# A change to a kernel

A Trainium2 kernel in raw Bass. Each change is traced through the code before it is run; then its result is given, and at the end why.

## The inputs

From the reference program:

~~~python
D_MODEL = 1024
BATCH = 1
SEQ = 1024
DEPTH = 1
DEC_BATCH = 8
DEC_SEQ = 1
PAST_LEN = 1024
PAGE_SIZE = 128
GLA_HEADS = 4
GLA_DK = D_MODEL // 16
GLA_DV = D_MODEL // 8
GLA_RANK = 16
GLA_TAU = 16.0
GLA_CHUNK = 16
DIFF_HEADS = 4
DIFF_HEAD_DIM = D_MODEL // 16
DIFF_V_DIM = 2 * DIFF_HEAD_DIM
Q_BLOCK = 128
GLA_QK = GLA_HEADS * GLA_DK
GLA_V = GLA_HEADS * GLA_DV
DIFF_QK = DIFF_HEADS * 2 * DIFF_HEAD_DIM
DIFF_V = DIFF_HEADS * DIFF_V_DIM
D_IN = 2 * GLA_QK + 2 * GLA_V + GLA_RANK + 2 * DIFF_QK + DIFF_V
D_MIX = GLA_V + DIFF_V
N_GROUPS = 4
EXPERTS_PER_GROUP = 4
N_EXPERTS = N_GROUPS * EXPERTS_PER_GROUP
EXPERT_FF = D_MODEL // 4
TOP_K_IN_GROUP = 2
EPS = 1e-6
kernel_name = 'hymba_gla_diffattn_hier_moe_step'
_drawn_inputs = setup_inputs
def setup_inputs(seed: int = 0) -> dict:
    key = jax.random.key(seed)
    ks = jax.random.split(key, 32)
    n_pages = PAST_LEN // PAGE_SIZE
    n_used = DEC_BATCH * n_pages
    n_pool = n_used + max(1, n_used // 4)
    def nrm(k, shape, scale):
        return jax.random.normal(k, shape, jnp.float32) * scale
    return {
        'x_prompt': nrm(ks[0], (BATCH, SEQ, D_MODEL), 1.0),
        'x_sample': nrm(ks[1], (DEC_BATCH, DEC_SEQ, D_MODEL), 1.0),
        'cache_k': nrm(ks[2], (DEPTH, n_pool, PAGE_SIZE, DIFF_HEADS, 2 * DIFF_HEAD_DIM), 1.0),
        'cache_v': nrm(ks[3], (DEPTH, n_pool, PAGE_SIZE, DIFF_HEADS, DIFF_V_DIM), 1.0),
        'state_gla': nrm(ks[4], (DEPTH, DEC_BATCH, GLA_HEADS, GLA_DK, GLA_DV), 1.0),
        'page_table': jax.random.permutation(ks[5], n_pool)[:n_used].reshape(DEC_BATCH, n_pages).astype(jnp.int32),
        'norm1_g': 1.0 + nrm(ks[6], (DEPTH, D_MODEL), 0.05),
        'w_in': nrm(ks[7], (DEPTH, D_MODEL, D_IN), D_MODEL ** -0.5),
        'w_a2': nrm(ks[8], (DEPTH, GLA_RANK, GLA_QK), GLA_RANK ** -0.5),
        'b_a': nrm(ks[9], (DEPTH, GLA_QK), 0.1),
        'gla_norm_g': 1.0 + nrm(ks[10], (DEPTH, GLA_DV), 0.05),
        'lambda_q1': nrm(ks[11], (DEPTH, DIFF_HEAD_DIM), 0.1),
        'lambda_k1': nrm(ks[12], (DEPTH, DIFF_HEAD_DIM), 0.1),
        'lambda_q2': nrm(ks[13], (DEPTH, DIFF_HEAD_DIM), 0.1),
        'lambda_k2': nrm(ks[14], (DEPTH, DIFF_HEAD_DIM), 0.1),
        'diff_norm_g': 1.0 + nrm(ks[15], (DEPTH, DIFF_V_DIM), 0.05),
        'w_out': nrm(ks[16], (DEPTH, D_MIX, D_MODEL), D_MIX ** -0.5),
        'norm2_g': 1.0 + nrm(ks[17], (DEPTH, D_MODEL), 0.05),
        'w_router_g': nrm(ks[18], (DEPTH, D_MODEL, N_GROUPS), D_MODEL ** -0.5),
        'b_router_g': nrm(ks[19], (DEPTH, N_GROUPS), 0.01),
        'w_router_e': nrm(ks[20], (DEPTH, N_GROUPS, D_MODEL, EXPERTS_PER_GROUP), D_MODEL ** -0.5),
        'b_router_e': nrm(ks[21], (DEPTH, N_GROUPS, EXPERTS_PER_GROUP), 0.01),
        'w_gate': nrm(ks[22], (DEPTH, N_EXPERTS, D_MODEL, EXPERT_FF), D_MODEL ** -0.5),
        'w_up': nrm(ks[23], (DEPTH, N_EXPERTS, D_MODEL, EXPERT_FF), D_MODEL ** -0.5),
        'w_down': nrm(ks[24], (DEPTH, N_EXPERTS, EXPERT_FF, D_MODEL), EXPERT_FF ** -0.5),
        'norm_f_g': 1.0 + nrm(ks[25], (D_MODEL,), 0.05),
    }
def setup_inputs(seed=0):
    import zlib
    import numpy as np
    out = dict(_drawn_inputs(seed))
    spreads = {}
    factors = {'b_router_g': 4.384, 'b_router_e': 5.61}
    for name, (base, spread) in spreads.items():
        noise = np.random.default_rng([zlib.crc32(name.encode()), seed]).standard_normal(out[name].shape)
        drawn = base * np.exp(spread * noise) if base else spread * noise
        out[name] = __import__('jax').numpy.asarray(drawn.astype(out[name].dtype))
    for name, factor in factors.items():
        out[name] = (out[name] * factor).astype(out[name].dtype)
    return out
~~~

## The kernel

This version passes the check below. Parts that the changes do not touch are left out, as marked.

~~~python
import math
from contextlib import ExitStack
import concourse.bass as bass
from concourse import mybir
F32 = mybir.dt.float32
F16 = mybir.dt.float16
I32 = mybir.dt.int32
ALU = mybir.AluOpType
ACT = mybir.ActivationFunctionType
AX = mybir.AxisListType.X
P = 128
D = 1024
KC = D // P
SEQ = 1024
NB = 8
T = SEQ + NB
NT = SEQ // P
H = 4
DK, DV = 64, 128
# ... lines 20 to 23 left out
CH = 344
# ... lines 25 to 30 left out
SC = 64.0
ISC2 = 1.0 / (SC * SC)
EPS = 1e-6
# ... lines 34 to 37 left out
DQ, GQK, CODE, GV, GR, DKG, DVG = range(7)
GROUPS = [("T", 1552, 512), ("T", 0, 512), ("T", 1536, RANK), ("N", 512, 512), ("N", 1024, 512),
          ("T", 2064, 512), ("N", 2576, 512)]
HALVES = []
for g, (_, c0, w) in enumerate(GROUPS):
# ... lines 43 to 51 left out
    for g, (kind, _, w) in enumerate(GROUPS):
# ... lines 53 to 59 left out
UNITS = proj_units()
UNIT_AT = {u: i for i, u in enumerate(UNITS)}
UNITS_TO = [sum(1 for u in UNITS if u[0] <= g) for g in range(len(GROUPS))]
DEC = {n: i + 1 for i, n in enumerate(("max", "exp_in", "sums", "masked", "new_in", "out1", "out2", "weights",
                                       "normed"))}
DEC_AT = 4
# ... lines 66 to 79 left out
    bank, nth, had = [], [], [0] * PB
    for u, (g, t, _) in enumerate(UNITS):
# ... lines 82 to 86 left out
BANK, NTH = unit_banks()
def build(nc, I, O):
    ctx = ExitStack()
    with ctx:
# ... lines 91 to 94 left out
        ps = ctx.enter_context(nc.psum_tensor("ps", [P, 8, 512], F32))
        hT_reg = sb("hT_reg", [P, 8 * T])
        mix_reg = sb("mix_reg", [P, 8 * T])
        w_reg = sb("w_reg", [P, 2 * 2048 + 2 * 4096])
# ... lines 99 to 104 left out
        stage = [w_reg[:, 2048 * s:2048 * (s + 1)] for s in range(2)]
# ... lines 106 to 144 left out
        junk = sb("junk", [P, D])
        ss = sb("ss", [P, 40])
        rst = sb("rst", [P, 40])
# ... lines 148 to 162 left out
        rinv = sb("rinv", [P, 3, H, 2])
# ... lines 164 to 187 left out
        zer16 = sb("zer16", [P, P], F16)
        identb = sb("identb", [P, P], F16)
        maskb = sb("maskb", [P, P], F16)
        xr = hT_reg[:, 0:2048].rearrange("p (s d) -> p s d", s=2)
        h2 = hT_reg[:, 2048:4096].rearrange("p (s d) -> p s d", s=2)
# ... lines 193 to 200 stand in the diff
        br = sb("br", [P, NG + NE])
        lg = sb("lg", [P, 9, NG + NE])
        gates = sb("gates", [P, 2, 9])
# ... lines 204 to 211 left out
        mst = [w_reg[:, 6144 * i:6144 * (i + 1)] for i in range(2)]
        gate = [kv[:, t // 4, 512 * (t % 4):512 * (t % 4) + 512] if t < NT else junk[:, 512:1024]
                for t in range(NT + 1)]
        f16 = lambda ap: ap.bitcast(F16)
# ... lines 216 to 219 left out
        egh, egl, euh, eul = [[f16(gu[i][j]).rearrange("p (k f) -> p k f", k=KC) for i in range(2)]
                              for j in range(4)]
        edh, edl = [[f16(gu[i][j]).rearrange("p (k f) -> p k f", k=2) for i in range(2)] for j in (4, 5)]
        xg = hT_reg[:, 0:4096].bitcast(F16).rearrange("p (s g c) -> p s g c", s=2, g=2)
        xT = hT_reg[:, 4096:4096 + 2 * KC * CAP].bitcast(F16).rearrange("p (s l k t) -> p s l k t", s=2, l=2, k=KC)
        yb = kv
        eg = junk[:, 0:2 * CAP]
        hid = junk[:, 2 * CAP:4 * CAP]
        hidh = gt[:, 0, 0:2 * CAP].bitcast(F16).rearrange("p (s f t) -> p s f t", s=2, f=2)
        hidl = gt[:, 1, 0:2 * CAP].bitcast(F16).rearrange("p (s f t) -> p s f t", s=2, f=2)
# ... lines 230 to 233 left out
        yg = [(w_reg[:, 2048 * t:2048 * (t + 1)] if t < 6 else mix_reg[:, 2048 * (t - 6):2048 * (t - 5)]).rearrange(
# ... lines 235 to 246 left out
        s_ms = sem("mean_squares")
        s_rs = sem("rstds")
# ... lines 249 to 254 left out
        s_wl = sem("w_lo")
        s_mm = sem("proj_unit")
# ... lines 257 to 300 left out
        s_wTe = sem("probs_transposed_read")
        s_pv = sem("attn_out")
        s_dsq = sem("attn_squares")
# ... lines 304 to 306 left out
        s_wo = [sem(f"w_out_stage{i}") for i in range(2)]
        s_woh = sem("w_out_hi")
        s_wol = sem("w_out_lo")
# ... lines 310 to 364 left out
        qd = nc.dram_tensor("q_scratch", [NB, 512], F32, kind="Internal").ap()
        h2d = nc.dram_tensor("h2_scratch", [T, 2 * D], F16, kind="Internal").ap()
        yd = nc.dram_tensor("y_scratch", [NE * CAP, D], F32, kind="Internal").ap()
        od = nc.dram_tensor("overflow_scratch", [NOV * P, D], F32, kind="Internal").ap()
        ck = I["cache_k"][0].rearrange("n p h e -> n p (h e)")
        cv = I["cache_v"][0].rearrange("n p h e -> n p (h e)")
        n_pool = I["cache_k"].shape[1]
        w_o = I["w_out"][0].rearrange("(k p) n -> p k n", p=P)
        UN = NT * H
# ... lines 374 to 380 stand in the diff
        def score_bank(u, m):
            return 2 * (u % 2) + m if u < 16 else 2 * m
        def scores(u, m):
# ... lines 384 to 386 left out
        REQ = [("d", i) for i in range(NT)] + [("x", t) for t in range(DEC_AT + 1)] + [("dec", 0)] \
            + [("x", t) for t in range(DEC_AT + 1, NT + 1)] \
            + [("f", t) for t in range(NT + 1)]
        def rcol(kind, t):
            if kind == "d":
                return slice(0, P), slice(4 * t, 4 * t + 4)
            if kind == "dec":
                return slice(0, NB), slice(36, 40)
            c = {"x": 0, "f": 16}[kind] + t
            return slice(0, rows(t)), slice(c, c + 1)
# ... lines 397 to 405 left out
        r_m, r_s, r_pt, r_mi, r_m1, r_m2, dd, r_tokv, r_valid = [work(9) for _ in range(9)]
        eg4, r_cand, ohg, r_le, oh1, oh2 = [work(9, 4) for _ in range(6)]
# ... lines 408 to 411 left out
        r_ne, r_oc, r_inc, r_ost = [work(16) for _ in range(4)]
# ... lines 413 to 433 left out
        def w_slot(sl, n):
            g, _, wd, off = HALVES[n]
# ... lines 436 to 449 left out
        def mix_hi(act, n, t, half):
            r = rows(t)
            act.wait_ge(s_mT, n + 1)
            act.activation(mixh[:, 4 * half:4 * half + 4, span(t)],
                           ps[:, 4 + n % 2, 0:4 * r].rearrange("p (k t) -> p k t", k=4),
                           ACT.Copy).then_inc(s_mh, 1)
        def mix_lo(dve, n, t, half):
# ... lines 457 to 459 left out
            dve.tensor_tensor(mixl[:, ks, span(t)],
                              ps[:, 4 + n % 2, 0:4 * r].rearrange("p (k t) -> p k t", k=4),
                              mixh[:, ks, span(t)], ALU.subtract).then_inc(s_ml, 1)
        def attn_hi_on(act, i):
            act.wait_ge(s_mT, MIXED + i + 1)
            act.activation(mixh[:, 4:8, span(i)], ps[:, 6 + i % 2, :].rearrange("p (k t) -> p k t", k=4),
                           ACT.Copy).then_inc(s_mh, 1)
        def attn_lo_on(dve, i):
            dve.wait_ge(s_mh, MIXED + i + 1)
            dve.tensor_tensor(mixl[:, 4:8, span(i)], ps[:, 6 + i % 2, :].rearrange("p (k t) -> p k t", k=4),
                              mixh[:, 4:8, span(i)], ALU.subtract).then_inc(s_ml, 1)
# ... lines 471 to 487 left out
        def _(sp):
            def load_x(t):
                sp.dma_start(xt(t), x_p[t] if t < NT else x_s).then_inc(s_x[X_SEM[t][0]], 16)
            def load_half(n):
                if n >= 2:
                    sp.wait_ge(s_wl, n - 1)
                _, c0, wd, _ = HALVES[n]
# ... lines 495 to 547 left out
            for n in range(HALVES_TO[DKG], HALVES_TO[DVG]):
                load_half(n)
            sp.wait_ge(s_sn, NB)
# ... lines 551 to 558 stand in the diff
                    sp.wait_ge(s_ks, 2)
                else:
                    sp.wait_ge(s_mx, NT + 1)
                for j in range(4):
                    i = NPG * (4 * (k // NPG) + j) + k % NPG
# ... lines 564 to 583 stand in the diff
            for t in range(-2, NT + 1):
                if t + 2 <= NT:
                    if t >= 0:
# ... lines 587 to 622 left out
            def overflow():
                sp.wait_ge(s_ovv, 1)
                for j in range(NOV):
                    sp.dma_start(od[P * j:P * j + P], junk[:]).then_inc(s_ovy, 16)
# ... lines 627 to 646 left out
        def _(pool):
# ... lines 648 to 670 left out
            for t in range(NT + 1):
                r = rows(t)
                pool.wait_ge(s_ms, t + 1)
                pool.tensor_tensor(rst[0:r, t:t + 1], rst[0:r, t:t + 1], neghalf[0:r, 0:1],
                                   ALU.pow).then_inc(s_rs, 1)
# ... lines 676 to 689 left out
            for t in range(NT + 1):
# ... lines 691 to 696 left out
                pool.tensor_tensor(g4, g4, glag[0:r].unsqueeze(1).to_broadcast([r, H, DV]), ALU.mult).then_inc(s_gs, 1)
# ... lines 698 to 700 left out
            pool.wait_ge(s_ms, NT + 2)
            pool.tensor_tensor(rst[:, 0:32], rst[:, 0:32], neghalf[:, 0:32], ALU.pow).then_inc(s_rs, 1)
            pool.wait_ge(s_ms, NT + 3)
            pool.tensor_tensor(rst[0:NB, 32:36], rst[0:NB, 32:36], neghalf[0:NB, 32:36],
                               ALU.pow).then_inc(s_rs, 1)
            def power(kind, t):
                pool.wait_ge(s_ms, NT + 3 + REQ.index((kind, t)) + 1)
                pr, cr = rcol(kind, t)
                pool.tensor_tensor(rst[pr, cr], rst[pr, cr], neghalf[pr, cr], ALU.pow).then_inc(s_rs, 1)
# ... lines 710 to 724 left out
            def split_first(done, s, part):
                dst, src, hi = expert_parts(s, 1)[part]
                pool.tensor_tensor(dst, src, hi, ALU.subtract).then_inc(done, 1)
# ... lines 728 to 779 left out
        def _(act):
# ... lines 781 to 787 left out
            def x_square(t):
# ... lines 789 to 792 left out
                act.activation(junk[0:r, :], xt(t)[0:r], ACT.Square, accum_out=ss[0:r, t:t + 1]).then_inc(s_ss, 1)
            def split_w(n):
                g = HALVES[n][0]
                if g >= 2:
                    act.wait_ge(s_mm, UNITS_TO[g - 2])
                act.wait_ge(s_w[n % 2], 16 * (n // 2 + 1))
                act.activation(w_slot(slot_h, n), w_stage(n), ACT.Copy, scale=SC).then_inc(s_wh, 1)
# ... lines 800 to 802 left out
            def h_hi(t):
                r = rows(t)
                for b in range(2):
                    bank = 4 + 2 * (t % 2) + b
                    act.wait_ge(s_xT, t + 1)
                    act.activation(hTh[:, 4 * b:4 * b + 4, span(t)],
                                   ps[:, bank, 0:4 * r].rearrange("p (k t) -> p k t", k=4),
                                   ACT.Copy).then_inc(s_hh, 1)
            def read_proj(g, blk, j, out, in_, scale, **kw):
                u = UNIT_AT[(g, blk, j)]
                act.wait_ge(s_mm, u + 1)
                return act.activation(out, in_, ACT.Copy, scale=scale, **kw), u
            def read_hi(u):
                g, blk, j = UNITS[u]
                act.wait_ge(s_mm, u + 1)
                act.activation((qdh if g == DQ else kdh)[:, blk, CH * j:CH * (j + 1)], ps[:, BANK[u], 0:CH], ACT.Copy,
                               scale=SC * ISC2).then_inc(s_hi, 1)
            def plain_read(u):
                g, blk, j = UNITS[u]
                act.wait_ge(s_mm, u + 1)
                act.activation(*plain_target(g, blk, j), ACT.Copy,
                               scale=plain_scale(g, blk)).then_inc(s_ev[BANK[u]], 1)
            def plain_reads(g, first=0):
                for u, (gg, _, _) in enumerate(UNITS):
                    if gg == g and u >= first and u % 2 == 0:
                        plain_read(u)
# ... lines 829 to 850 left out
            act.activation(qn, ps[0:NB, 4, :], ACT.Copy, scale=1.0 / SC).then_inc(s_knr, 1)
# ... lines 852 to 861 left out
            act.activation(dsc, dsc, ACT.Exp, scale=DK ** -0.5).then_inc(s_deca, 1)
            squares = [NT + 1]
            def out_square(r, t, h):
                act.wait_ge(s_ss, squares[0])
                act.activation(junk[0:r, 0:DV], gv[0:r, t, DV * h:DV * h + DV], ACT.Square,
                               accum_out=ss[0:r, H * t + h:H * t + h + 1]).then_inc(s_ss, 1)
# ... lines 868 to 872 left out
            def gate_read(t):
                r = rows(t)
                u = UNIT_AT[(GR, t, 0)]
                act.wait_ge(s_mm, u + 1)
# ... lines 877 to 882 left out
                act.activation(gate[t][0:r], ps[0:r, BANK[u], :], ACT.Copy, scale=ISC2).then_inc(s_ev[BANK[u]], 1)
                act.wait_ge(s_ev[BANK[u]], NTH[u])
                link(act.activation(gt[0:r, t % 2], gt[0:r, t % 2], ACT.Ln, bias=1.0))
                act.activation(gt[0:r, t % 2], gt[0:r, t % 2], ACT.Exp, scale=-1.0).then_inc(s_ge, 1)
            for p in range(2):
# ... lines 888 to 894 left out
                for i, buf in enumerate((ea, ek, eb, ed)):
                    act.wait_ge(s_arg, 4 * p + i + 1)
                    act.activation(buf, buf, ACT.Exp, scale=1.0 / TAU).then_inc(s_exp, 1)
                    if i == 1:
                        gate_read(4 * p + 1)
                act.activation(es, bc, ACT.Exp, scale=1.0 / TAU).then_inc(s_exp, 1)
                gate_read(4 * p + 2)
                gate_read(4 * p + 3)
                for c in range(NT + 1):
                    if c < NT:
# ... lines 905 to 908 left out
                        act.activation(kdn[:, n % 2], ps[:, 2, 0:P], ACT.Copy).then_inc(s_kdn, 1)
                    if c >= 1:
                        n = p * NT + c - 1
                        act.wait_ge(s_o, n + 1)
                        act.activation(gv[:, c - 1, 256 * p:256 * p + 256], ps[:, 6 + n % 2, 0:256],
                                       ACT.Copy).then_inc(s_oev, 1)
                    if c >= 2:
                        out_squares(p, c - 2)
                if p == 1:
                    split_group(DKG)
# ... lines 919 to 921 left out
            for i in range(12):
                read_hi(UNIT_AT[(DKG, 0, 0)] + i)
                if i == 2:
                    act.wait_ge(s_ks, 2)
                    act.activation(gv[0:NB, NT, :], ps[0:NB, 4, :], ACT.Copy).then_inc(s_osr, 1)
                    act.wait_ge(s_osr, 1)
                    for h in range(H):
                        out_square(NB, NT, h)
                if 3 <= i:
# ... lines 931 to 939 stand in the diff
                act.wait_ge(s_kn, t + 2)
                if t >= 4:
                    act.wait_ge(s_kout[t % 4], 16 * (t // 4))
                act.activation(knat[0:r, t % 4], ps[0:r, 4 + (t + 1) % 2, :], ACT.Copy,
                               scale=1.0 / SC).then_inc(s_knr, 1)
                act.wait_ge(s_knr, t + 2)
                dst = O["k_prompt"][0, 0, t * P:(t + 1) * P].rearrange("p h e -> p (h e)") if t < NT \
                    else O["k_sample"][0, :, 0].rearrange("b h e -> b (h e)")
# ... lines 948 to 957 stand in the diff
                    n = (i + 1) * P
                    for m in range(2):
                        act.wait_ge(s_nm, 2 * u + m + 1)
                        if u >= 3 and m == 0:
                            act.wait_ge(s_wT, FILL0[u - 2])
                        act.activation(prob[:, u % 3, m, 0:n], scores(u, m), ACT.Exp, scale=DK ** -0.5 * ISC2,
                                       bias=mxn[:, u % 2, m:m + 1],
                                       accum_out=rsum[:, i % 3, h, m:m + 1]).then_inc(s_p, 1)
                if 2 <= u < UN + 2:
                    v = u - 2
                    i = v // H
                    for f in range(fills(v)):
                        w = min(4, i + 1 - 4 * f)
                        act.wait_ge(s_wT, FILL0[v] + f + 1)
                        if v >= 2 and f == 0:
                            act.wait_ge(s_pv, v - 1)
# ... lines 974 to 980 stand in the diff
                if u == 8:
                    act.wait_ge(s_vq, VQ)
# ... lines 983 to 997 stand in the diff
                if t <= NT:
                    r = rows(t)
# ... lines 1000 to 1004 left out
                    else:
                        act.wait_ge(s_dsq, UN)
                    act.activation(junk[0:r], x1[0:r, t], ACT.Square, accum_out=ss[0:r, t:t + 1]).then_inc(s_x1q, 1)
# ... lines 1008 to 1011 left out
                    act.activation(h2s[0:r, t % 2, 0:D], h2[0:r, t % 2], ACT.Copy).then_inc(s_h2h, 1)
                if t == DEC_AT:
                    act.wait_ge(s_dcm, 1)
                    act.wait_ge(s_x1q, t + 1)
                    for h in range(H):
                        if h:
                            act.wait_ge(s_deca, 2 + h)
                        act.activation(junk[0:NB, 0:DV], dod[:, DV * h:DV * h + DV], ACT.Square,
                                       accum_out=ss[0:NB, 36 + h:37 + h]).then_inc(s_deca, 1)
                if t == DEC_AT + 2:
                    act.wait_ge(s_mT, MIXED + NT + 1)
                    act.activation(mixh[:, 4:8, SEQ:T], ps[:, 7, 0:4 * NB].rearrange("p (k b) -> p k b", k=4),
                                   ACT.Copy).then_inc(s_mh, 1)
                if t >= 1:
# ... lines 1026 to 1030 left out
                    act.activation(h2T[:, v % 2, 0, :, 0:r], bank16(4)[:, 0:8 * r].rearrange("p (k t) -> p k t", k=KC),
                                   ACT.Copy)
                    act.activation(h2T[:, v % 2, 1, :, 0:r], bank16(5)[:, 0:8 * r].rearrange("p (k t) -> p k t", k=KC),
                                   ACT.Copy).then_inc(s_hTh, 1)
# ... lines 1035 to 1039 left out
            def split_gate_up(s, loaded):
                act.wait_ge(s_mw[s], loaded)
                for dst, src, _ in expert_parts(s, 0)[0:2]:
                    act.activation(dst, src, ACT.Copy, scale=SC).then_inc(s_mh2, 1)
            def split_down(s, loaded):
                act.wait_ge(s_mwd[s], loaded)
                dst, src, _ = expert_parts(s, 0)[2]
                act.activation(dst, src, ACT.Copy, scale=SC).then_inc(s_mhd, 1)
            def read_tokens(s, f, n):
                act.wait_ge(s_eT, n)
                act.activation(xT[:, s, f // 2, 4 * (f % 2):4 * (f % 2) + 4],
                               bank16(0)[:, 0:4 * CAP].rearrange("p (k t) -> p k t", k=4), ACT.Copy).then_inc(s_ea, 1)
            def slot(i, off, e=None):
# ... lines 1053 to 1055 left out
                if e != NE:
                    act.wait_ge(s_gup, at(1, 1))
                    act.activation(eg, ps[:, 2, 0:2 * CAP], ACT.Exp, scale=-ISC2).then_inc(s_sg, 1)
# ... lines 1059 to 1062 left out
                    act.activation(hidh[:, s], hid.rearrange("p (f t) -> p f t", f=2), ACT.Copy).then_inc(s_hh2, 1)
                if e != 0:
# ... lines 1065 to 1069 left out
                    act.activation(yb[0:CAP1, 1 - s, D:D + 512], ps[0:CAP1, 6, :], ACT.Copy, scale=ISC2).then_inc(s_ya, 1)
# ... lines 1071 to 1076 left out
            for s, part, loaded, n, done in ((0, 0, s_mw, 32, s_mh2), (0, 1, s_mw, 32, s_mh2), (0, 2, s_mwd, 16, s_mhd),
                                             (1, 0, s_mw, 32, s_mh2), (1, 1, s_mw, 32, s_mh2)):
                act.wait_ge(loaded[s], n)
                dst, src, _ = expert_parts(s, 0)[part]
                act.activation(dst, src, ACT.Copy, scale=SC)
                act.activation(src, src, ACT.Copy, scale=SC).then_inc(done, 1)
# ... lines 1083 to 1085 left out
            def overflow():
                with act.Fori(0, NOV) as j:
# ... lines 1088 to 1096 left out
                    act.activation(ovxT[:, 0], bank16(0).rearrange("p (k t) -> p k t", k=KC), ACT.Copy).then_inc(s_ova, 1)
                    act.wait_ge(s_ovp, p("gate_up"))
                    act.activation(ove, ps[:, 2, 0:2 * P], ACT.Exp, scale=-ISC2).then_inc(s_ova, 1)
                    act.wait_ge(s_ovv, v("hidden"))
                    act.activation(ovhh, ovhid.rearrange("p (f t) -> p f t", f=2), ACT.Copy).then_inc(s_ova, 1)
                    act.wait_ge(s_ovp, p("down"))
                    act.activation(yb[:, 0, 0:512], ps[:, 4, :], ACT.Copy, scale=ISC2).then_inc(s_ova, 1)
            when_overflow(act, overflow)
            for t in range(NT + 1):
# ... lines 1106 to 1108 left out
                act.activation(gt2[0:rows(t)], x1[0:rows(t), t], ACT.Square,
                               accum_out=ss[0:rows(t), 16 + t:17 + t]).then_inc(s_fs, 1)
        @block.vector
        def _(dve):
# ... lines 1113 to 1128 left out
            def x_mean(t):
                r = rows(t)
                dve.wait_ge(s_ss, t + 1)
                dve.tensor_scalar(rst[0:r, t:t + 1], ss[0:r, t:t + 1], 1.0 / D, EPS, ALU.mult,
                                  ALU.add).then_inc(s_ms, 1)
            def x_norm(t):
                r = rows(t)
                dve.wait_ge(s_rs, t + 1)
                dve.scalar_tensor_tensor(xt(t)[0:r], xt(t)[0:r], rst[0:r, t:t + 1], gbc[0:r, :], ALU.mult,
                                         ALU.mult).then_inc(s_xn, 1)
            def split_w(n):
                dve.wait_ge(s_wh, n + 1)
                dve.scalar_tensor_tensor(w_slot(slot_l, n), w_stage(n), SC, w_slot(slot_h, n), ALU.mult,
                                         ALU.subtract).then_inc(s_wl, 1)
# ... lines 1143 to 1153 left out
            def read_lo(u):
                g, blk, j = UNITS[u]
                hi, lo, n = (qdh, qdl, u) if g == DQ else (kdh, kdl, u - UNIT_AT[(DKG, 0, 0)] + 12)
                cs = slice(CH * j, CH * (j + 1))
# ... lines 1158 to 1160 left out
            def plain_read(u):
                g, blk, j = UNITS[u]
                dve.wait_ge(s_mm, u + 1)
                dve.tensor_scalar(*plain_target(g, blk, j), plain_scale(g, blk), None,
                                  ALU.mult).then_inc(s_ev[BANK[u]], 1)
# ... lines 1166 to 1188 left out
            def plain_reads(g, after=()):
                after = list(after)
                for u, (gg, blk, j) in enumerate(UNITS):
                    if gg != g or u % 2 == 0:
                        continue
                    plain_read(u)
                    for n in after.pop(0) if after else ():
                        page_scores(n)
# ... lines 1197 to 1222 left out
            dve.tensor_tensor(dsc, dsc, dmb[:].rearrange("p (b m) -> p b m", m=8).unsqueeze(2).to_broadcast(
                [P, NB, NPG, 8]), ALU.subtract).then_inc(s_dec, 1)
# ... lines 1225 to 1229 left out
            for p in range(2):
                for j in range(3):
                    cs = slice(CH * j, CH * (j + 1))
# ... lines 1233 to 1246 left out
                dve.tensor_tensor(per_chunk(ea), b3, m0.to_broadcast([P, NT, P]), ALU.subtract).then_inc(s_arg, 1)
                dve.tensor_tensor(k3[:, :, 0:64], m0.to_broadcast([P, NT, 64]), b3[:, :, 0:64], ALU.subtract)
                dve.tensor_tensor(k3[:, :, 64:P], m1.to_broadcast([P, NT, 64]), b3[:, :, 64:P],
                                  ALU.subtract).then_inc(s_arg, 1)
                dve.tensor_tensor(per_chunk(eb), b3[:, :, 64:P], m1.to_broadcast([P, NT, 64]),
                                  ALU.subtract).then_inc(s_arg, 1)
                dve.tensor_tensor(per_chunk(ed), last.to_broadcast([P, NT, P]), b3, ALU.subtract).then_inc(s_arg, 1)
# ... lines 1254 to 1313 left out
            dve.tensor_scalar(rst[:, 0:32], ss[:, 0:32], 1.0 / DV, EPS, ALU.mult, ALU.add).then_inc(s_ms, 1)
# ... lines 1315 to 1329 left out
            def gated(t):
# ... lines 1331 to 1334 left out
                if t == 0:
                    dve.wait_ge(s_rs, NT + 2)
                if t == NT:
                    dve.wait_ge(s_rs, NT + 3)
                for h in range(H):
                    hs = slice(DV * h, DV * h + DV)
                    ins = dve.scalar_tensor_tensor(gt[0:r, t % 2, hs], gv[0:r, t, hs],
                                                   rst[0:r, H * t + h:H * t + h + 1], gate[t][0:r, hs], ALU.mult,
                                                   ALU.mult)
                ins.then_inc(s_mx, 1)
            for i in range(12):
                read_lo(UNIT_AT[(DKG, 0, 0)] + i)
# ... lines 1347 to 1352 left out
                if i == 5:
                    dve.wait_ge(s_ss, NT + 1 + H * (NT + 1))
                    dve.tensor_scalar(rst[0:NB, 32:36], ss[0:NB, 32:36], 1.0 / DV, EPS, ALU.mult,
# ... lines 1356 to 1375 stand in the diff
                    dve.wait_ge(s_qk, 2 * u + ms.stop)
                    if u < 16:
                        sc = ps[:, score_bank(u, 0):score_bank(u, 0) + 2, 0:(u // H + 1) * P]
                    else:
                        sc = scores(u, ms.start)
                    link(dve.tensor_reduce(mxs[:, u % 2, ms], sc, AX, ALU.max))
                    dve.tensor_scalar(mxn[:, u % 2, ms], mxs[:, u % 2, ms], -DK ** -0.5 * ISC2, None,
                                      ALU.mult).then_inc(s_nm, ms.stop - ms.start)
# ... lines 1384 to 1389 stand in the diff
                    v = u - 1
                    i, h = v // H, v % H
                    n = (i + 1) * P
                    dve.wait_ge(s_p, 2 * v + 2)
                    link(dve.reciprocal(rinv[:, i % 3, h], rsum[:, i % 3, h]))
                    link(dve.scalar_tensor_tensor(comb[:, 0:1], rinv[:, i % 3, h, 1:2], rsum[:, i % 3, h, 0:1], nlam,
# ... lines 1396 to 1403 stand in the diff
                        ins = dve.tensor_tensor(vmask[:, s].rearrange("p (h v) -> p h v", h=H),
                                                ps[:, 6 + s, :].rearrange("p (h v) -> p h v", h=H),
                                                lhead[:].unsqueeze(2).to_broadcast([P, H, DV]), ALU.mult)
                    ins.then_inc(s_dec, 1)
                if u == 1:
# ... lines 1409 to 1413 left out
                    dve.tensor_tensor(dex[:, 0], pmax, nmax, ALU.subtract)
                    dve.tensor_tensor(dex[:, 1], snew, nmax, ALU.subtract).then_inc(s_dec, 1)
# ... lines 1416 to 1418 left out
                if u == 5:
# ... lines 1420 to 1423 left out
                    link(dve.tensor_tensor(dex, dex, rden.unsqueeze(1).to_broadcast([NB, 2, 8]), ALU.mult))
                    d4 = dex.rearrange("p i (h m) -> p i h m", m=2)
                    dve.tensor_copy(dcw[:, 0], d4[:, 0, :, 0])
                    dve.tensor_scalar(dcw[:, 1], d4[:, 0, :, 1], nlam[0:NB], None, ALU.mult)
                    dve.scalar_tensor_tensor(dcw[:, 2], d4[:, 1, :, 1], nlam[0:NB], d4[:, 1, :, 0], ALU.mult,
# ... lines 1429 to 1436 stand in the diff
                        dve.wait_ge(s_mT, MIXED + i - 1)
                    for h in range(H):
                        hs = slice(DV * h, DV * h + DV)
# ... lines 1440 to 1443 left out
            link(dve.tensor_scalar(wrh[:], wr[:], SC, None, ALU.mult))
            dve.scalar_tensor_tensor(wrl[:], wr[:], SC, wrh[:], ALU.mult, ALU.subtract).then_inc(s_wrs, 1)
            dve.wait_ge(s_g1, 32)
            link(dve.tensor_scalar(gbc[:], gbc[:], SC, None, ALU.mult))
            for t in range(NT + 3):
                if t <= NT:
                    r = rows(t)
                    dve.wait_ge(s_xr[t % 2], 16 * (t // 2 + 1))
                    for half in range(2):
                        cs = slice(512 * half, 512 * half + 512)
                        dve.wait_ge(s_om, 2 * t + half + 1)
                        dve.scalar_tensor_tensor(x1[0:r, t, cs], ps[0:r, 2 * (t % 2) + half, :], ISC2, xr[0:r, t % 2, cs],
                                                 ALU.mult, ALU.add).then_inc(s_x1, 1)
                    dve.wait_ge(s_x1q, t + 1)
                    normed("x", t, D)
                    dve.scalar_tensor_tensor(h2[0:r, t % 2], x1[0:r, t], rst[0:r, t:t + 1], gbc[0:r], ALU.mult,
# ... lines 1460 to 1464 left out
                    dve.tensor_tensor(h2s[0:r, t % 2, D:2 * D], h2[0:r, t % 2], h2s[0:r, t % 2, 0:D],
                                      ALU.subtract).then_inc(s_h2l, 1)
                if t == DEC_AT:
                    dve.wait_ge(s_deca, 2 + H)
                    normed("dec", 0, DV)
# ... lines 1470 to 1474 left out
                if t == DEC_AT + 2:
                    dve.wait_ge(s_mh, MIXED + NT + 1)
                    dve.tensor_tensor(mixl[:, 4:8, SEQ:T], ps[:, 7, 0:4 * NB].rearrange("p (k b) -> p k b", k=4),
                                      mixh[:, 4:8, SEQ:T], ALU.subtract).then_inc(s_ml, 1)
# ... lines 1479 to 1493 left out
            dve.tensor_tensor(eg4, lgg, r_m.unsqueeze(2).to_broadcast([P, 9, 4]), ALU.subtract).then_inc(s_re, 1)
# ... lines 1495 to 1503 left out
            dve.tensor_tensor(dd, r_m2, r_m1, ALU.subtract).then_inc(s_re, 1)
# ... lines 1505 to 1576 left out
            def split_gate_up(s, n):
                for j, (dst, src, hi) in enumerate(expert_parts(s, 1)[0:2]):
                    dve.wait_ge(s_mh2, n + (j + 1))
                    dve.scalar_tensor_tensor(dst, src, SC, hi, ALU.mult, ALU.subtract).then_inc(s_mlo, 1)
            def split_down(s, n):
                dve.wait_ge(s_mhd, n + 1)
                dst, src, hi = expert_parts(s, 1)[2]
                dve.scalar_tensor_tensor(dst, src, SC, hi, ALU.mult, ALU.subtract).then_inc(s_mld, 1)
# ... lines 1585 to 1687 left out
        def _(pe):
# ... lines 1689 to 1702 left out
            def project(g, after=None, only=None):
                kind, _, wd = GROUPS[g]
# ... lines 1705 to 1707 left out
                for (gg, blk, j) in UNITS:
# ... lines 1709 to 1716 left out
                    for k in range(KC):
                        if kind == "T":
                            m = min(P, wd)
                            cs = slice(CH * j, CH * (j + 1))
# ... lines 1721 to 1851 left out
            def between_keys(blk, j):
# ... lines 1853 to 1860 left out
                if i in (6, 9, 11):
                    value_quad((6, 9, 11).index(i))
            project(DKG, after=between_keys)
            for u in range(UNIT_AT[(DKG, 3, 2)] - 3, UNIT_AT[(DKG, 3, 2)] + 1):
# ... lines 1865 to 1867 left out
            def between_values(t, _):
# ... lines 1869 to 1871 left out
            project(DVG, after=between_values)
# ... lines 1873 to 1877 left out
            def product(t):
                r = rows(t)
                pe.wait_ge(s_wol, KC // 2)
                pe.wait_ge(s_ml, MIXED + t + 1)
                pe.wait_ge(s_p, 2 * UN)
                if t >= 2:
                    pe.wait_ge(s_x1, 2 * (t - 1))
                for half in range(2):
# ... lines 1886 to 1892 stand in the diff
            pe.wait_ge(s_knr, NT + 2)
            for u in range(UN + 7):
                if u < UN:
# ... lines 1896 to 1909 left out
                    for c in range(0, n if u < 16 else 0, 512):
                        ks = slice(c, min(n, c + 512))
                        own = ks.stop == n
                        for part, (lh, rh) in enumerate(((qdh, kdh), (qdh, kdl), (qdl, kdh))):
# ... lines 1914 to 1920 left out
                if 2 <= u < UN + 2:
# ... lines 1922 to 1933 left out
                if 3 <= u < UN + 3:
# ... lines 1935 to 1944 left out
                    ins.then_inc(s_pv, 1)
# ... lines 1946 to 1958 left out
            for t in range(NT + 3):
                if t == DEC_AT + 2:
                    pe.wait_ge(s_dec, DEC["normed"])
# ... lines 1962 to 1966 left out
                if 1 <= t <= NT + 1:
# ... lines 1968 to 1973 left out
                    else:
                        pe.wait_ge(s_wTe, FILL0[UN])
# ... lines 1976 to 2002 left out
            def transpose_tokens(s, loaded, e4, e2):
                pe.wait_ge(s_gx[s], loaded)
                for f in range(4):
                    lo, kh = f // 2, f % 2
                    if e2 is not None or f >= 2:
                        pe.wait_ge((s_ea, s_ev2)[kh], (0 if e2 is None else e2) + lo)
# ... lines 2009 to 2014 left out
            def slot(i, off, e=None):
# ... lines 2016 to 2033 left out
                if e != 0:
# ... lines 2035 to 2040 left out
                    for g, (r0, r1) in enumerate(((0, P), (P, CAP))):
                        for half in range(2):
                            cs = slice(512 * half, 512 * half + 512)
# ... lines 2044 to 2050 left out
            def overflow():
                with pe.Fori(0, NOV) as j:
# ... lines 2053 to 2073 left out
                    for half in range(2):
                        cs = slice(512 * half, 512 * half + 512)
# ... lines 2076 to 2098 left out
~~~

## The check

Each version is built for the chip and then run in the instruction-level simulator with its race detector on. The run must end, and the outputs must be finite and agree with the reference within bounds. A version can fail by a data race, a semaphore race, a deadlock, NaN or inf, wrong values, a read of memory that it has not written, or a refusal by the build. The simulator fills memory that was never written with NaN and refuses most reads of bytes that still belong to an earlier tile.

## Change 1, to the kernel above

~~~diff
--- before.py
+++ after.py
@@ -193,8 +193,8 @@
         h2s = hT_reg[:, 4096:6144].bitcast(F16).rearrange("p (s d) -> p s d", s=2)
         h2T = hT_reg[:, 6144:8192].bitcast(F16).rearrange("p (s l k t) -> p s l k t", s=2, l=2, k=KC)
         x1 = dg_reg[:, 0:9 * D].rearrange("p (t d) -> p t d", t=9)
-        woh = w_reg[:, 4096:8192].bitcast(F16).rearrange("p (k n) -> p k n", k=KC)
-        wol = w_reg[:, 8192:12288].bitcast(F16).rearrange("p (k n) -> p k n", k=KC)
+        wo_hl = [[w_reg[:, o + 2048 * lo:o + 2048 * (lo + 1)].bitcast(F16).rearrange("p (k n) -> p k n", k=KC // 2)
+                  for lo in range(2)] for o in (8192, 4096)]
         wr = sb("wr", [P, KC, NG + NE])
         wrh = sb("wrh", [P, KC, NG + NE], F16)
         wrl = sb("wrl", [P, KC, NG + NE], F16)
@@ -374,7 +374,9 @@
         VBUF = [0 if k < VQ_ONE else (k - VQ_ONE + 1) % 3 for k in range(VQ)]
         VNTH = [VBUF[:k + 1].count(VBUF[k]) for k in range(VQ)]
         VBEFORE = [max([i for i in range(k) if VBUF[i] == VBUF[k]], default=-1) for k in range(VQ)]
-        WO_AT = (3, 6, 9, 12)
+        WO_AT = (2, 6)
+        def wo_part(c, lo):
+            return wo_hl[c // 2][lo][:, 2 * (c % 2):2 * (c % 2) + 2]
         def fills(u):
             return (u // H + 1 + 3) // 4
         FILL0 = [sum(fills(v) for v in range(u)) for u in range(UN + 1)]
@@ -551,8 +553,18 @@
             for a in range(2):
                 sp.dma_start(O["gla_sample"][0].rearrange("b (a h) k v -> a (h k) b v", a=2)[a],
                              st[:, a]).then_inc(s_out, 16)
+            def load_wo(c):
+                if c >= 2:
+                    sp.wait_ge(s_wol, c - 1)
+                else:
+                    sp.wait_ge(s_wl, len(HALVES))
+                sp.dma_start(stage[c % 2].rearrange("p (k n) -> p k n", k=2),
+                             w_o[:, 2 * c:2 * c + 2]).then_inc(s_wo[c % 2], 16)
             sp.wait_ge(s_out, 32)
             for k in range(VQ):
+                if k == 2:
+                    load_wo(0)
+                    load_wo(1)
                 if VBEFORE[k] >= 0:
                     sp.wait_ge(s_vq, VBEFORE[k] + 1)
                 elif VBUF[k] == 0:
@@ -564,20 +576,13 @@
                     page = sp.value_load(ptab[0:1, i:i + 1], min_val=0, max_val=n_pool - 1)
                     sp.dma_start(vq[VBUF[k]][:, j], cv[bass.ds(page, 1)].rearrange("n p c -> p (n c)")
                                  ).then_inc(s_vp[VBUF[k]], 16)
-            def load_wo(c):
-                if c >= 2:
-                    sp.wait_ge(s_wol, c - 1)
-                else:
-                    sp.wait_ge(s_wl, len(HALVES))
-                sp.dma_start(stage[c % 2].rearrange("p (k n) -> p k n", k=2),
-                             w_o[:, 2 * c:2 * c + 2]).then_inc(s_wo[c % 2], 16)
             for t in range(NT + 1):
                 u = UNIT_AT[(DVG, t, 0)]
                 sp.wait_ge(s_ev[BANK[u]], NTH[u])
                 dst = O["v_prompt"][0, 0, t * P:(t + 1) * P].rearrange("p h e -> p (h e)") if t < NT \
                     else O["v_sample"][0, :, 0].rearrange("b h e -> b (h e)")
                 sp.dma_start(dst, vd[0:rows(t), t]).then_inc(s_out, 16)
-            for c in range(KC // 2):
+            for c in range(2, KC // 2):
                 load_wo(c)
             sp.wait_ge(s_wTe, FILL0[UN])
             sp.wait_ge(s_pv, UN)
@@ -931,9 +936,17 @@
                     mix_hi(act, i - 3, i - 3, 0)
                 if i == 7:
                     split_group(DVG)
+            def split_wo(c):
+                if c == 0:
+                    act.wait_ge(s_mm, UNITS_TO[DKG])
+                act.wait_ge(s_wo[c % 2], 16 * (c // 2 + 1))
+                act.activation(wo_part(c, 0), stage[c % 2].rearrange("p (k n) -> p k n", k=2), ACT.Copy,
+                               scale=SC).then_inc(s_woh, 1)
             for t in range(NT + 1):
                 r = rows(t)
                 u = UNIT_AT[(DVG, t, 0)]
+                if t in (3, 5):
+                    split_wo(t // 2 - 1)
                 if u % 2 == 0:
                     act.wait_ge(s_mm, u + 1)
                     act.activation(*plain_target(DVG, t, 0), ACT.Copy, scale=ISC2).then_inc(s_ev[BANK[u]], 1)
@@ -948,10 +961,6 @@
                 act.dma_start(dst, knat[0:r, t % 4]).then_inc(s_kout[t % 4], 16)
             for i in range(4):
                 act.wait_ge(s_kout[i], 16 * (NT // 4 + (i == 0)))
-            def split_wo(c):
-                act.wait_ge(s_wo[c % 2], 16 * (c // 2 + 1))
-                act.activation(woh[:, 2 * c:2 * c + 2], stage[c % 2].rearrange("p (k n) -> p k n", k=2), ACT.Copy,
-                               scale=SC).then_inc(s_woh, 1)
             for u in range(UN + 7):
                 if u < UN:
                     i, h = u // H, u % H
@@ -974,7 +983,7 @@
                         act.activation(wT[:, v % 2, 4 * f:4 * f + w], ps[:, 4 + (FILL0[v] + f) % 2, 0:P * w].rearrange(
                             "p (j q) -> p j q", j=w), ACT.Copy).then_inc(s_wTe, 1)
                 if u in WO_AT:
-                    split_wo(WO_AT.index(u))
+                    split_wo(2 + WO_AT.index(u))
                 if u == 3:
                     act.wait_ge(s_dec, DEC["new_in"])
                     act.activation(dex, dex, ACT.Exp, scale=DK ** -0.5).then_inc(s_deca, 1)
@@ -983,15 +992,15 @@
                     act.wait_ge(s_dec, DEC["new_in"])
                     act.wait_ge(s_qd, 16)
                     act.dma_start(gbc[:], I["norm2_g"][0].partition_broadcast(P)).then_inc(s_g1, 16)
-                if u % H == 3 and 7 <= u < UN + 7:
-                    i = (u - 7) // H
-                    act.wait_ge(s_pv, H * (i + 1))
-                    for h in range(H):
-                        if i or h:
-                            act.wait_ge(s_dsq, H * i + h)
-                        act.activation(junk[:, 0:DV], ps[:, 6 + i % 2, DV * h:DV * h + DV], ACT.Square,
-                                       scale=rinv[:, i % 3, h, 0:1], accum_out=ss[:, 4 * i + h:4 * i + h + 1]
-                                       ).then_inc(s_dsq, 1)
+                if 4 <= u < UN + 4:
+                    v = u - 4
+                    i, h = v // H, v % H
+                    act.wait_ge(s_pv, v + 1)
+                    if v >= H:
+                        act.wait_ge(s_dsq, v - H + 1)
+                    act.activation(junk[:, DV * h:DV * h + DV], ps[:, 6 + i % 2, DV * h:DV * h + DV], ACT.Square,
+                                   scale=rinv[:, i % 3, h, 0:1], accum_out=ss[:, 4 * i + h:4 * i + h + 1]
+                                   ).then_inc(s_dsq, 1)
                 if u % H == 2 and 10 <= u:
                     attn_hi_on(act, (u - 10) // H)
             for t in range(NT + 2):
@@ -1356,20 +1365,27 @@
                                       ALU.add).then_inc(s_ms, 1)
                 if i == 7:
                     split_group(DVG)
-            plain_reads(DVG)
+            def split_wo(c):
+                dve.wait_ge(s_woh, c + 1)
+                dve.scalar_tensor_tensor(wo_part(c, 1), stage[c % 2].rearrange("p (k n) -> p k n", k=2), SC,
+                                         wo_part(c, 0), ALU.mult, ALU.subtract).then_inc(s_wol, 1)
+            odd = [u for u, (g, _, _) in enumerate(UNITS) if g == DVG and u % 2]
+            for n, u in enumerate(odd):
+                plain_read(u)
+                if n in (1, 2):
+                    split_wo(n - 1)
             dve.wait_ge(s_lexp, 1)
             link(dve.scalar_tensor_tensor(nlam, lamw[:, 3:4], -LAM_INIT, lamw[:, 2:3], ALU.add, ALU.subtract))
             dve.wait_ge(s_par, 16 * N_PAR)
             link(dve.tensor_scalar(dgain[:], dgain[:], SC * (1.0 - LAM_INIT), None, ALU.mult))
-            def split_wo(c):
-                dve.wait_ge(s_woh, c + 1)
-                dve.scalar_tensor_tensor(wol[:, 2 * c:2 * c + 2], stage[c % 2].rearrange("p (k n) -> p k n", k=2), SC,
-                                         woh[:, 2 * c:2 * c + 2], ALU.mult, ALU.subtract).then_inc(s_wol, 1)
+            def mean(kind, t, n):
+                pr, cr = rcol(kind, t)
+                dve.tensor_scalar(rst[pr, cr], ss[pr, cr], 1.0 / n, EPS, ALU.mult, ALU.add).then_inc(s_ms, 1)
+            def rooted(kind, t):
+                dve.wait_ge(s_rs, NT + 3 + REQ.index((kind, t)) + 1)
             def normed(kind, t, n):
-                pr, cr = rcol(kind, t)
-                k = REQ.index((kind, t))
-                dve.tensor_scalar(rst[pr, cr], ss[pr, cr], 1.0 / n, EPS, ALU.mult, ALU.add).then_inc(s_ms, 1)
-                dve.wait_ge(s_rs, NT + 3 + k + 1)
+                mean(kind, t, n)
+                rooted(kind, t)
             def maxima(u):
                 maps = (slice(0, 2),) if u < 16 else (slice(0, 1), slice(1, 2))
                 for ms in maps:
@@ -1384,6 +1400,9 @@
             for u in range(UN + 8):
                 if u % H == 3 and 11 <= u:
                     attn_lo_on(dve, (u - 11) // H)
+                if u % H == 0 and u >= 8:
+                    dve.wait_ge(s_dsq, H * ((u - 8) // H + 1))
+                    mean("d", (u - 8) // H, DV)
                 if u < UN:
                     maxima(u)
                 if 1 <= u <= UN:
@@ -1396,8 +1415,8 @@
                                                   ALU.mult, ALU.mult))
                     dve.scalar_tensor_tensor(prob[:, v % 3, 0, 0:n], prob[:, v % 3, 1, 0:n], comb[:, 0:1],
                                              prob[:, v % 3, 0, 0:n], ALU.mult, ALU.add).then_inc(s_wc, 1)
-                if u in WO_AT:
-                    split_wo(WO_AT.index(u))
+                if u - 1 in WO_AT:
+                    split_wo(2 + WO_AT.index(u - 1))
                 if u == 0:
                     dve.wait_ge(s_vq, VQ)
                     for s in range(2):
@@ -1429,8 +1448,7 @@
                                              ALU.add).then_inc(s_dec, 1)
                 if u % H == 0 and u >= 8:
                     i = (u - 8) // H
-                    dve.wait_ge(s_dsq, H * (i + 1))
-                    normed("d", i, DV)
+                    rooted("d", i)
                     f = comb4[:, i % 2]
                     link(dve.tensor_tensor(f, rst[:, 4 * i:4 * i + 4], rinv[:, i % 3, :, 0], ALU.mult))
                     if i >= 2:
@@ -1886,7 +1904,8 @@
                     cs = slice(512 * half, 512 * half + 512)
                     for k in range(KC):
                         ins = split_mm(ps[0:r, 2 * (t % 2) + half, :], mixh[:, k, span(t)], mixl[:, k, span(t)],
-                                       woh[:, k, cs], wol[:, k, cs], k == 0, k == KC - 1)
+                                       wo_hl[k // 4][0][:, k % 4, cs], wo_hl[k // 4][1][:, k % 4, cs], k == 0,
+                                       k == KC - 1)
                     ins.then_inc(s_om, 1)
             for u in range(len(UNITS) - PB, len(UNITS)):
                 pe.wait_ge(s_ev[BANK[u]], NTH[u])
~~~

### Trace

1. Hunks in order.
 - `woh`/`wol` become `wo_hl`: chunks 0,1 in `w_reg` 8192:12288 and chunks 2,3 in 4096:8192, each as a hi and a lo half.
 - `WO_AT = (2, 6)`, and a new helper `wo_part`.
 - SP: `load_wo(0)` and `load_wo(1)` move to `k == 2` of the value-page loop. Chunks 2,3 stay after the v outputs. Semaphores `s_wl`, `s_wol`, `s_wo`.
 - ACT: `split_wo` moves up, is called at t = 3 and 5 of the DVG loop, and waits `s_mm` for chunk 0. Chunks 2,3 are split at u = 2 and 6.
 - ACT: attention squares go from four per row block to one per unit. Buffers: `junk` 0:512, PSUM banks 6,7, `ss`, `s_dsq`, `s_pv`.
 - DVE: `plain_reads(DVG)` becomes a loop with `split_wo` at n = 1, 2. `normed` is cut into `mean` and `rooted`. The "d" mean moves ahead of `maxima`. Chunks 2,3 are split at u = 3 and 7.
 - PE: `product` indexes `wo_hl[k // 4]`.

2. Shapes. Each `wo_hl` piece is 2048 fp32, or 4096 F16, viewed as 4 x 1024. `wo_part(c, lo)` takes rows 2*(c%2) and the next one. Chunks 0..3 therefore cover k = 0..7, and `product` reads `[k // 4][..][:, k % 4, cs]`, the same rows. Each chunk is written by ACT (hi) and DVE (lo), four increments of each semaphore in all. `pe.wait_ge(s_wol, KC // 2)` waits for 4. This agrees.

3. Can the early splits overwrite weights still in use? Units per group are 12, 12, 3, 9, 9, 12, 9, so DVG begins at unit 57. `act.wait_ge(s_mm, UNITS_TO[DKG])` waits for 57, when every DKG matmul is done. Chunks 2,3 at u = 2 and 6 follow ACT's `s_nm` waits for units 0..2. Those come from DVE after PE scores, which PE issues after `project(DVG)`; the Trainium skill's tensor-engine page states that matmuls complete in program order. The layout of `slot_h` and `slot_l` is left out. The sizing `2 * 2048 + 2 * 4096` fits one 4096-column slot per group parity, but that is not proved here.

4. Staging buffers. `load_wo(0)` waits `s_wl >= len(HALVES)`, so every lo split has read the stages, each after its hi split. `load_wo(2)` waits `s_wol` 1 and `load_wo(3)` waits `s_wol` 2, so each stage's previous reader has ended. `s_wo[c % 2]` reaches 16 and then 32, as ACT waits.

5. Can SP block at `k == 2`? The full `s_wl` needs DVE's `split_group(DVG)` at i = 7 of the key loop. PE then needs only `value_quad(0)`, called at i = 6, whose pages were issued at k = 0. The third quad is needed at i = 11, after i = 7. The DVG halves are loaded before the page loop. No cycle appears in the printed lines.

6. DVG loop. Unit 57 + t is odd for even t, so DVE reads t = 0, 2, 4, 6, 8 and ACT reads 1, 3, 5, 7. DVE after t = 2 waits for `s_woh` 1, which ACT produces at t = 3 before its own read. ACT's earlier waits are `s_kn` up to 4 and unit 1. DVE after t = 4 waits for `s_woh` 2, which ACT gives at t = 5 after `s_kn` 6. Neither asks for a DVE read beyond t = 4. PE's bank waits and `between_values` are left out; no dependency on a later DVE read is printed.

7. The mean split. At u = 8 DVE waits `s_dsq >= 4`. ACT produces squares 0..3 at u = 4..7. Square 3 at ACT u = 7 needs `s_pv >= 4`, from PE iteration 6. ACT's exp of unit 7 needs only DVE's maxima of unit 7, already done. The last wait, u = 36, asks for 32, met by v = 31 at ACT u = 35. `s_ms` increments keep the order of `REQ`, d0..d7. `rooted` waits for the same value as `normed` did. This is live and ordered.

8. `junk`. Unit v writes `junk[:, DV*h:DV*h+DV]` after `s_dsq >= v - H + 1`, which is completion of unit v-4, the previous writer of those columns. The later x1 squares wait `s_dsq >= UN`. Columns 512:1024 are untouched. `rinv` for the unit is written before `comb` is formed, and `s_wc` leads on to the transposes and PV. This closes.

9. Banks 6 and 7. The removed block waited `act.wait_ge(s_pv, H * (i + 1))`, so all four heads of block i were in the bank before any square read it. The new line is `act.wait_ge(s_pv, v + 1)`, and the read is `ps[:, 6 + i % 2, DV * h:DV * h + DV]`. For v = 0, ACT at u = 4 reads bank 6, columns 0:128, once PV of unit 0 has ended. Heads 1, 2 and 3 of block 0 also belong in bank 6, since the square reads them there. Does anything hold PE back from PV of unit 1 during that read?

10. PV of unit 1 sits in PE iteration 4 (`3 <= u < UN + 3`). Its input is `wT` of unit 1, which ACT copies at u = 3 (`v = u - 2`). That copy comes before the square of unit 0 at u = 4. Also at u = 4, ACT copies `wT` of unit 2 before the square, so PE can be given unit 2's operands as well. ACT's order therefore does not protect the read.

11. Could the left-out PE lines 1935 to 1944 wait on `s_dsq`? They are unchanged by the diff. In the earlier code the first square of block 0 waited for `s_pv` 4, so a PE wait for a square before PV of units 1..3 would have deadlocked the passing version. Such a wait therefore cannot be there. Any other ACT increment that PE can wait on before PV 1 would have to follow square 0 in the new order to help. In the passing order square 0 stood at u = 7 behind `s_pv` 4, so anything after it was equally out of reach of PV 1.

12. A middle trip: v = 17 (i = 4, h = 1) is read at ACT u = 21 from bank 6 after `s_pv` 18. PV of unit 18 writes bank 6, columns 256:384, with `wT` copied at u = 20. It is unordered in the same way. For h = 3 the next PV goes to the other bank, so heads 0..2 of each block are exposed. At the last block, v = 28..30 in bank 7 repeat it.

13. The columns differ, so the bytes do not overlap. The Trainium skill's PSUM page, however, states that a TensorE write and a ScalarE read in one bank and quadrant at once raise `PSUM_COLLISION` even at disjoint columns, and that guarding must be by bank, not by address. Both accesses span all 128 partitions, so all quadrants are shared. Other visible readers keep to whole finished banks: `attn_lo_on` follows `s_mh`, and product reads go bank by bank with `s_om`.

14. Weighing. The weight relocation, staging, junk slices and mean split all close on printed waits, apart from the unseen slot layout. The fault met first is the square of unit 0 reading PSUM bank 6 while PV of unit 1 writes it, with no ordering either way. The missing order holds on every schedule, for three heads of every block. Forecast: a PSUM bank conflict. The remaining doubt is whether the detector counts accesses to disjoint columns of one bank.

Verdict before the run: it fails with a data race (chance of passing: 23 in 100).

### Result

The version failed with a data race.

~~~text
PsumBankConflict: PSUM bank conflict (core 0): Activation READ(ps) and the earlier PE WRITE(ps) both use PSUM bank 6, partitions 0-31, and nothing orders them: the earlier instruction is PE instruction #2055 and engine Activation is only synchronized with PE instructions through #2054.
Prior Instruction I-8501 :  PE Matmult wait:S[probs_transposed_read]>=2 out=[dt.float32@ps_set+3200:[[4096, 128], [1, 128]]] in=[dt.float32@dg_reg_set+8384:[[12864, 128], [1, 128]], dt.float32@hT_reg_set+7168:[[8256, 128], [1, 128]]] start_tensor_calc=True stop_tensor_calc=True tile_size=(128, 128) tile_position=(0, 0)  update:S[attn_out]++1
Current Instruction I-3418 : ACT Activation wait:S[attn_out]>=1 out=[dt.float32@junk_set:[[1024, 128], [1, 128]], dt.float32@ss_set:[[40, 128], [1, 1]]] in=[dt.float32@ps_set+3072:[[4096, 128], [1, 128]], 0, dt.float32@rinv_set:[[24, 128], [1, 1]], 0] func=ActivationFunctionType.Square  update:S[attn_squares]++1
~~~

## Trying a fix

Steps 9 to 13 found it: instruction I-3418 reads bank 6 after `attn_out` 1 while I-8501, the next head's matmul, writes there. PE must wait for each preceding square; ACT must issue that square before its new unit's waits, so per-unit squares stay and no cycle forms.

~~~diff
--- before.py
+++ after.py
@@ -963,4 +963,13 @@
                 act.wait_ge(s_kout[i], 16 * (NT // 4 + (i == 0)))
             for u in range(UN + 7):
+                if 4 <= u < UN + 4:
+                    v = u - 4
+                    i, h = v // H, v % H
+                    act.wait_ge(s_pv, v + 1)
+                    if v >= H:
+                        act.wait_ge(s_dsq, v - H + 1)
+                    act.activation(junk[:, DV * h:DV * h + DV], ps[:, 6 + i % 2, DV * h:DV * h + DV], ACT.Square,
+                                   scale=rinv[:, i % 3, h, 0:1], accum_out=ss[:, 4 * i + h:4 * i + h + 1]
+                                   ).then_inc(s_dsq, 1)
                 if u < UN:
                     i, h = u // H, u % H
@@ -993,13 +1002,4 @@
                     act.wait_ge(s_qd, 16)
                     act.dma_start(gbc[:], I["norm2_g"][0].partition_broadcast(P)).then_inc(s_g1, 16)
-                if 4 <= u < UN + 4:
-                    v = u - 4
-                    i, h = v // H, v % H
-                    act.wait_ge(s_pv, v + 1)
-                    if v >= H:
-                        act.wait_ge(s_dsq, v - H + 1)
-                    act.activation(junk[:, DV * h:DV * h + DV], ps[:, 6 + i % 2, DV * h:DV * h + DV], ACT.Square,
-                                   scale=rinv[:, i % 3, h, 0:1], accum_out=ss[:, 4 * i + h:4 * i + h + 1]
-                                   ).then_inc(s_dsq, 1)
                 if u % H == 2 and 10 <= u:
                     attn_hi_on(act, (u - 10) // H)
@@ -1951,4 +1951,6 @@
                                                prob[:, v % 3, 0, P * (4 * f + j):P * (4 * f + j) + P], ident[:])
                         ins.then_inc(s_wT, 1)
+                if 4 <= u < UN + 3:
+                    pe.wait_ge(s_dsq, u - 3)
                 if 3 <= u < UN + 3:
                     v = u - 3
~~~

Before PV of unit u - 3, PE now waits for squares 0 to u - 4. ACT issues square u - 4 at the head of iteration u, after PV from PE iteration u - 1, so the printed waits form no cycle. The largest PE wait is 31 of 32 increments. The left-out PE lines and a later fault that this one hid are the remaining risks; both seem smaller than the cure is firm. Chance of passing: 86 in 100.

The patched version passed the check.

The run confirms the order between squares and PV matmuls in the simulator; the patched version was not run on a chip. It cures the fault, giving up the overlap of a square with the next PV. "PE must wait for each preceding square" is too wide: head 0 goes to the other bank. "ACT must issue that square before" is unproven: no run kept it in its place together with the PE wait, and the PE lines that issue the scores from unit 16 on are left out. Another repair, not run here, would put the squares back in their old place at u = 7, 11 and so on, behind the wait for the whole block. That wait at u = 4 would deadlock, since PV of unit 3 needs the `wT` copy that ACT makes at u = 5.

## Why change 1 failed

All four heads of a row block share a bank, `ps[:, 6 + i % 2, ...]`. Before the change `act.wait_ge(s_pv, H * (i + 1))` protected it: the block's last PV had ended before its first square. The rule comes from the Trainium skill's PSUM page: a TensorE write and a ScalarE read in one bank and quadrant at once collide even at disjoint columns, and the read can return wrong data. A chip would be harmed whenever the two overlap; not run.

The trace in hindsight. The forecast was right, and steps 9 to 11 and 13 decided it. Step 12 says more than the printed lines show where it calls v = 17 unordered "in the same way", and so does step 14 with "three heads of every block". From unit 16 on the scores are issued in left-out PE lines, and if they come after the PV of the same iteration, ACT's wait for the exp would order that PV before the square. The message shows the conflict for unit 0 only. Step 7 is too strong where it says that the exp of unit 7 needs only DVE's maxima: `act.wait_ge(s_wT, FILL0[u - 2])` holds it as well, harmlessly there. The last sentence of step 11 passes over the ACT increments that lie between square 0's new place at u = 4 and its old one at u = 7; they are out of reach of PV 1 because the exp of unit 5 needs scores that PE issues in iteration 5, after that PV. Step 11 inferred from the earlier kernel's liveness that left-out PE lines held no wait on the squares; the message bears that out for this pair. Step 14's doubt whether disjoint columns count is settled: they do. Step 3 left the slot layout open, and steps 5, 6 and 8 leaned on partly unprinted lines. The patched version keeps the early `split_wo`, the `junk` slices and the mean split and passes, so the simulator raises no objection to them.

To carry over. When a wait for a whole PSUM bank's matmuls is loosened to one per column slice, check whether TensorE can still write another slice of that bank, in the same partition quadrants, during the read; disjoint columns do not protect it.
